# A change to a kernel

A Trainium2 kernel in Tile. Each change is traced through the code before it is run; then its result is given, and at the end why.

## The inputs

From the reference program:

~~~python
D_MODEL = 1024
BATCH = 1
SEQ = 1024
DEPTH = 1
DEC_BATCH = 1
DEC_SEQ = 2048
PAST_LEN = 128
N_META = 16
GRID_W = 64
EPS = 1e-6
NEG = -1e30
NA_HEADS = 8
NA_HEAD_DIM = 64
NA_WIDTH = NA_HEADS * NA_HEAD_DIM
NA_WIN_ROWS = 8
NA_WIN_COLS = 16
NA_QBLOCK = 16
NA_KCOLS = 32
ML_HEADS = 4
ML_HEAD_DIM = 128
ML_WIDTH = ML_HEADS * ML_HEAD_DIM
ML_CHUNK = 64
ML_CONV = 3
SPLITS = (NA_WIDTH, NA_WIDTH, NA_WIDTH, NA_WIDTH, 2 * ML_WIDTH, ML_WIDTH, ML_WIDTH, ML_WIDTH, 4 * ML_HEADS, 2 * D_MODEL)
N_IN = sum(SPLITS)
SPLIT_IDX = tuple(int(s) for s in np.cumsum(SPLITS)[:-1])
GATE_OFF = 4 * NA_WIDTH + 5 * ML_WIDTH
kernel_name = 'hybrid_na_mlstm_encoder'
_drawn_inputs = setup_inputs
def setup_inputs(seed: int = 0) -> dict:
    key = jax.random.key(seed)
    ks = jax.random.split(key, 16)
    f32 = jnp.float32
    nrm = jax.random.normal
    x_prompt = nrm(ks[0], (BATCH, SEQ, D_MODEL), f32)
    x_sample = nrm(ks[1], (DEC_BATCH, DEC_SEQ, D_MODEL), f32)
    meta_tokens = nrm(ks[2], (N_META, D_MODEL), f32)
    g_pre = 1.0 + 0.02 * nrm(ks[3], (DEPTH, D_MODEL), f32)
    w_in = nrm(ks[4], (DEPTH, D_MODEL, N_IN), f32) * (D_MODEL ** -0.5)
    b_in = 0.02 * nrm(ks[5], (DEPTH, N_IN), f32)
    fb = jnp.linspace(3.0, 6.0, ML_HEADS, dtype=f32)
    b_in = b_in.at[:, GATE_OFF + ML_HEADS:GATE_OFF + 2 * ML_HEADS].add(fb)
    b_in = b_in.at[:, GATE_OFF + 3 * ML_HEADS:GATE_OFF + 4 * ML_HEADS].add(fb)
    na_rpb = 0.1 * nrm(ks[6], (DEPTH, NA_HEADS, 2 * NA_WIN_ROWS - 1, 2 * NA_WIN_COLS - 1), f32)
    ml_conv_w = nrm(ks[7], (DEPTH, ML_CONV, 2 * ML_WIDTH), f32) * (ML_CONV ** -0.5)
    ml_head_g = 1.0 + 0.02 * nrm(ks[8], (DEPTH, ML_WIDTH), f32)
    w_a = nrm(ks[9], (DEPTH, NA_WIDTH, D_MODEL), f32) * (NA_WIDTH ** -0.5)
    w_b = nrm(ks[10], (DEPTH, ML_WIDTH, D_MODEL), f32) * (ML_WIDTH ** -0.5)
    w_out = nrm(ks[11], (DEPTH, D_MODEL, D_MODEL), f32) * (D_MODEL ** -0.5)
    g_post = 1.0 + 0.02 * nrm(ks[12], (DEPTH, D_MODEL), f32)
    return {'x_prompt': x_prompt, 'x_sample': x_sample, 'meta_tokens': meta_tokens, 'g_pre': g_pre,
            'w_in': w_in, 'b_in': b_in, 'na_rpb': na_rpb, 'ml_conv_w': ml_conv_w, 'ml_head_g': ml_head_g,
            'w_a': w_a, 'w_b': w_b, 'w_out': w_out, 'g_post': g_post}
def setup_inputs(seed=0):
    import zlib
    import numpy as np
    out = dict(_drawn_inputs(seed))
    spreads = {}
    factors = {'na_rpb': 17.943, 'ml_head_g': 13.156, 'g_post': 12.096}
    for name, (base, spread) in spreads.items():
        noise = np.random.default_rng([zlib.crc32(name.encode()), seed]).standard_normal(out[name].shape)
        drawn = base * np.exp(spread * noise) if base else spread * noise
        out[name] = __import__('jax').numpy.asarray(drawn.astype(out[name].dtype))
    for name, factor in factors.items():
        out[name] = (out[name] * factor).astype(out[name].dtype)
    return out
~~~

## The kernel

This version passes the check below. Parts that the changes do not touch are left out, as marked.

~~~python
from collections import deque
from contextlib import ExitStack
from itertools import chain
import numpy as np
import concourse.bass as bass
import concourse.tile as tile
from concourse import mybir
F32 = mybir.dt.float32
F32R = mybir.dt.float32r
I32 = mybir.dt.int32
AF = mybir.ActivationFunctionType
ALU = mybir.AluOpType
PSUM = bass.MemoryType.PSUM
DRAM = bass.MemoryType.DRAM
P = 128
TCARGS = dict(schedule_with_timeline_sim=True)
D = 1024
KT = D // P
NM = 16
# ... lines 20 to 24 left out
BIG = 1e30
# ... lines 26 to 31 left out
CB = 2
# ... lines 33 to 61 left out
def _consts():
# ... lines 63 to 91 left out
    trimask = np.where(np.stack([le, ge]), 0.0, -BIG).astype(np.float32)
    return dict(
# ... lines 94 to 96 left out
        trimask=np.ascontiguousarray(trimask.transpose(1, 0, 2)),
# ... lines 98 to 104 left out
class K:
# ... lines 106 to 147 left out
    def setup(self, ctx):
        tc, nc, i = self.tc, self.nc, self.i
        self.cp = cp = ctx.enter_context(tc.tile_pool(name="cp", bufs=1))
# ... lines 151 to 164 left out
        o = self.ones.rearrange("p (a b) -> p a b", a=1).to_broadcast([P, 4, P])
# ... lines 166 to 203 left out
    def wload(self, most=2):
# ... lines 205 to 214 left out
    def wpump(self, most=NBW, parts=1, copy=None):
        nc, wp = self.nc, self.wp
        self.wload()
        while self.wraw and self.wout < most:
# ... lines 219 to 222 left out
            if key[0] == "s":
                src = self.ssum(*key[1:]).rearrange("p a c -> p (a c)")
                self.behind(nc.scalar.activation(hi[:, :n], src, AF.Copy))
# ... lines 226 to 229 left out
            else:
                for a in range(parts):
# ... lines 232 to 234 left out
                    else:
                        nc.scalar.activation(hi[:, c], raw[:, c], AF.Copy)
# ... lines 237 to 247 left out
    def wflush(self, most=99):
# ... lines 249 to 257 left out
    def rsum(self, xs, res, first=None, pin=False):
# ... lines 259 to 274 left out
    def rdiag(self, r, xr):
        dg = xr[:, :512].rearrange("p (q t) -> p q t", q=4)
        for q in range(4):
            if q % 2:
                self.nc.scalar.activation(dg[:, q], self.ident, AF.Copy, scale=r[:, q:q + 1])
# ... lines 280 to 282 left out
    def rrows(self, dg, out, tag):
        p = self.psum(tag, [P, 512])
        self.nc.tensor.matmul(p, self.ones, dg, start=True, stop=True)
        self.nc.scalar.activation(out, p, AF.Copy)
# ... lines 287 to 290 left out
    def xsplit(self, x, xt, e, base, gpre):
        nc = self.nc
        for k in (2 * e, 2 * e + 1):
            g, v = gpre[:, k:k + 1], xt[:, k % 2]
            h = x[0][:, k, base:base + v.shape[1]]
            nc.scalar.activation(h, v, AF.Copy, scale=g)
# ... lines 297 to 311 left out
    def opening(self, xp):
# ... lines 313 to 334 left out
        g = self.gpre.rearrange("p (k a) -> p k a", a=1).to_broadcast([P, KT, NM])
        nc.vector.tensor_tensor(xm, xm, g, op=ALU.mult)
        nc.scalar.activation(x[0][:, :, :NM], xm, AF.Copy)
# ... lines 338 to 357 left out
        def rows():
# ... lines 359 to 361 left out
            nc.scalar.activation(self.rm, p[:, :NM], AF.Copy)
# ... lines 363 to 382 left out
    def build_half(self, s, t0, res):
# ... lines 384 to 395 left out
        if (s, t0) in self.XF:
# ... lines 397 to 400 left out
            for e in range(4):
                h = x[0][:, 2 * e:2 * e + 2, :512]
                self.behind(nc.scalar.activation(h, xts[e], AF.Copy))
# ... lines 404 to 437 left out
        else:
# ... lines 439 to 451 left out
            for e in range(4):
                h = x[0][:, 2 * e:2 * e + 2, :512]
                self.behind(nc.scalar.activation(h, xts[e], AF.Copy))
# ... lines 455 to 458 left out
    def xkeep(self, s, t0, x):
        where = [j for j, g in enumerate(PLAN) if g[:2] == (s, t0 // 1024 * 1024)]
        self.XF.pop((s, t0), None)
        if where[-1] - where[0] >= len(where):
            self.xkept[s, t0] = []
            for x, part in zip(x, "hl"):
# ... lines 465 to 549 left out
    def tm_unit(self, col, halves, wd):
# ... lines 551 to 560 left out
        for j, (x, s, c, n, cnt, tok) in enumerate(todo):
            st = wp.tile([P, 2, WU], F32, name="stT", bufs=4)
            pair = s and tok is not None and 2 * wd <= 512
            for a in range(cnt):
# ... lines 565 to 568 left out
                for k in range(KT):
                    wh, wl = ws[k // 4][0][:, k % 4, :], ws[k // 4][1][:, k % 4, :]
                    if tok is None:
                        both = [(p[:48, :wd], self.xmm[:, k, :], wh), (o, self.xmm[:, k, :NM], wl)]
                        for y, (out, lhs, rhs) in enumerate(both if k < KT - 1 else both[::-1]):
                            nc.tensor.matmul(out, lhs, rhs, start=k == y == 0, stop=k == KT - 1 and y == 1, skip_group_check=True)
                    else:
                        xh, xl = x[0][:, k, xs], x[1][:, k, xs]
                        nc.tensor.matmul(o, xh, wh, start=k == 0 and not (pair and a), stop=False, skip_group_check=True)
                        nc.tensor.matmul(o, xh, wl, start=False, stop=False, skip_group_check=True)
                        nc.tensor.matmul(o, xl, wh, start=False, stop=k == KT - 1, skip_group_check=True)
# ... lines 580 to 585 left out
                if tok is None:
                    nc.scalar.activation(st[:n, 1, :wd], p[32:48, :wd], AF.Copy)
# ... lines 588 to 594 left out
                elif a:
                    two = bb[:, :wd].rearrange("p (t c) -> p t c", t=1).to_broadcast([P, 2, wd])
# ... lines 597 to 635 left out
    def prebuild(self, s, t0, first=False):
# ... lines 637 to 688 left out
    def sfactor(self, u):
        nc = self.nc
        xh, xl = self.sf[u]
        for j, x in enumerate(self.staged.popleft()):
            h = xh[:, 2 * j:2 * j + 2]
            self.behind(nc.scalar.activation(h, x, AF.Copy))
# ... lines 695 to 842 left out
    def tevac(self, n, u, a):
# ... lines 844 to 848 left out
        bias = self.sbias(n, j).rearrange("p (t c) -> p t c", t=1).to_broadcast([P, 2, 256])
# ... lines 850 to 882 left out
    def smeta(self, n, u, w):
# ... lines 884 to 888 left out
        for k in range(4):
            nc.tensor.matmul(p[:48, :256], self.xmm[:, k0 + k, :], w[0][:, k], start=k == 0, stop=False, skip_group_check=True)
            nc.tensor.matmul(p[:NM, :256], self.xmm[:, k0 + k, :NM], w[1][:, k], start=False, stop=k == 3, skip_group_check=True)
        t = self.wp.tile([P, HALF], F32, name="mlow", tag="st", bufs=4)[:NM, :256]
        nc.scalar.activation(t, p[32:48, :256], AF.Copy)
        add = lambda o, x, y: nc.vector.tensor_tensor(o, x, y, op=ALU.add)
        if u == 1:
            q["M"] = self.wp.tile([P, 2, 256], F32, name="mt", tag="thT", bufs=1)[:NM]
            add(q["M"][:, 0], p[:NM, :256], t)
            nc.scalar.activation(q["M"][:, 1], q["M"][:, 0], AF.Copy)
# ... lines 899 to 921 left out
    def sstream(self, visits, nxt):
# ... lines 923 to 929 left out
        after, scaled, free = None, 0, 0
        for n, u in self.sorder(visits):
# ... lines 932 to 955 left out
            for a in range(2):
# ... lines 957 to 959 left out
                for h in range(2):
                    if tm:
                        o, xs = p[:, 256 * h:256 * h + 256], slice(256 * a + P * h, 256 * a + P * h + P)
                        for k in range(4):
                            nc.tensor.matmul(o, xh[:, k, xs], w[0][:, k], start=fresh and k == h == 0, stop=False, skip_group_check=True)
                            nc.tensor.matmul(o, xh[:, k, xs], w[1][:, k], start=False, stop=False, skip_group_check=True)
                            nc.tensor.matmul(o, xl[:, k, xs], w[0][:, k], start=False, stop=k == 3, skip_group_check=True)
                    else:
                        for k in (2 * h, 2 * h + 1):
                            self.mm3(p, w[0][:, a, k], w[1][:, a, k], xh[:, k], xl[:, k], start=fresh and k == 0, stop=k == 3, skip_group_check=True)
# ... lines 970 to 1039 left out
    def group(self, s, t0, meta, cols, reuse, nxt):
# ... lines 1041 to 1043 left out
        for j, (kind, c) in enumerate(jobs):
# ... lines 1045 to 1047 left out
            if j == 1 and s == 0:
                self.sx = ExitStack()
                self.s0 = self.sx.enter_context(self.tc.tile_pool(name="s0", bufs=1, side="right", reuse_waits="tile"))
# ... lines 1051 to 1124 left out
    def na(self, s, rts):
        tc, nc, i = self.tc, self.nc, self.i
        rows = _row_types(SEQLEN[s] // 64)
        with tc.tile_pool(name=f"na{s}{rts[0]}", bufs=1, side="right", reuse_waits="tile") as np_:
# ... lines 1129 to 1177 left out
    def na_prep(self, np_, s, rows, heads, j):
# ... lines 1179 to 1204 left out
        self.behind(nc.scalar.activation(sv[0:64], qr[0:64], AF.Copy, scale=0.125))
        yield
        nc.scalar.activation(qb[0:64], stk[0:64].bitcast(F32), AF.Copy)
        nc.vector.scalar_tensor_tensor(sv[64:128], qr[0:64], 0.125, sv[0:64].bitcast(F32), op0=ALU.mult, op1=ALU.subtract)
        self.behind(nc.scalar.activation(kd[0:64, :ns, :], kr[0:64, :ns, :], AF.Copy))
        yield
        nc.scalar.activation(kd[64:128, :ns, :], kd[0:64, :ns, :].bitcast(F32), AF.Copy)
# ... lines 1212 to 1215 left out
        self.behind(nc.scalar.activation(vt[:ks, :, 0], vv, AF.Copy))
# ... lines 1217 to 1243 left out
    def na_scale(self, np_, unit):
# ... lines 1245 to 1247 left out
        nc.scalar.activation(pr_[:, :N], pr_[:, :N], AF.Copy, scale=sm)
    def na_turn(self, np_, unit, rows):
# ... lines 1250 to 1256 left out
        nc.scalar.activation(pts[:ks, :nb, 0, :], pt[:ks, :nb], AF.Copy)
        nc.vector.tensor_tensor(pts[:ks, :nb, 1, :], pt[:ks, :nb], pts[:ks, :nb, 0, :].bitcast(F32), op=ALU.subtract)
        unit[4] = pts
    def na_out(self, np_, unit, s):
# ... lines 1261 to 1269 left out
        if cb % 2:
            yv = yg.rearrange("p (r b c) -> p b r c", r=8, b=4)[h0:h0 + 64, cb - 1:cb + 1]
            rc = lambda x: x.rearrange("p b (r c) -> p b r c", r=8)
            nc.scalar.activation(yv, rc(av[64:128, :, 0:P]), AF.Copy)
            for c in (0, P):
                nc.vector.tensor_tensor(yv, rc(av[0:64, :, c:c + P]), yv, op=ALU.add)
        if hh and cb == 3:
            nc.vector.tensor_tensor(yg, yg, zt, op=ALU.mult)
            if self.y and self.y[0] == (s, rt) and pr in self.ylate:
                _, yh, yl = self.y
                nc.scalar.activation(yh[:, pr], yg, AF.Copy)
# ... lines 1281 to 1286 left out
    def ml_gates(self, s, keep, mp, res):
# ... lines 1288 to 1291 left out
        t = lambda n, sh, dt=F32, bufs=1: mp.tile(sh, dt, name=n, bufs=bufs)
        kt = lambda n: keep.tile([P, NC_, 4], F32, name=n, bufs=1)
# ... lines 1294 to 1320 left out
        def one(d):
# ... lines 1322 to 1330 left out
            pa = self.psum("tr", [P, 512])
            nc.tensor.transpose(pa[:NR, :P], aTf, self.ident)
            aR = t("g_aR", [NR, P], bufs=2)
            nc.scalar.activation(aR, pa[:NR, :P], AF.Copy)
# ... lines 1335 to 1342 left out
            nc.scalar.activation(rg, pg[0:1, :NR], AF.Copy)
# ... lines 1344 to 1371 left out
            nc.scalar.activation(aR, aR, AF.Exp, bias=uend)
            fs = t("g_fs", [NR, 1], bufs=2)
            nc.scalar.activation(fs, uend, AF.Exp, bias=mpc)
            yield
            pu = self.psum("tr", [P, 512])
            nc.tensor.transpose(pu[:, :NR], uR, self.ident[:NR, :NR])
            em = kt(f"g_em{d}")
            nc.vector.tensor_tensor(em.rearrange("p c h -> p (c h)"), pu[:, :NR], bT.rearrange("p c h -> p (c h)"), op=ALU.subtract)
            nc.scalar.activation(em, em, AF.Exp)
            dg = t("g_dg", [NR, NR], bufs=2)
            nc.vector.tensor_scalar(dg, self.ident[:NR, :NR], fs, None, op0=ALU.mult)
            yield
            for name, x in (("e", cm), ("w", aR)):
                pe = self.psum("tr", [P, 512])
                nc.tensor.transpose(pe[:, :NR], x, self.ident[:NR, :NR])
                eT = kt(f"g_{name}T{d}")
                nc.vector.tensor_copy(eT.rearrange("p c h -> p (c h)"), pe[:, :NR])
                out[d][name] = eT
                yield
            pf = self.psum("tr", [P, 512])
            nc.tensor.matmul(pf[:, :NR], self.ones[:NR, :], dg, start=True, stop=True)
            fsb = kt(f"g_fb{d}")
            nc.vector.tensor_copy(fsb.rearrange("p c h -> p (c h)"), pf[:, :NR])
            out[d].update(a=aT, em=em, f=fsb)
        out = [{}, {}]
        both = [one(d) for d in range(2)]
        while both:
            both = [x for x in both if next(x, "end") != "end"]
            yield A_G * (1 if s else 1.5)
        res += out
    def cprep(self, s, h, is_k, a, b):
        nc = self.nc
        src = (self.MK if is_k else self.MQ)[s][h]
        p0, p1, end = NM + a if a or not is_k else 0, NM + b, NM + SEQLEN[s]
        n, e = p1 - p0, NM if p0 < NM else 0
        if s:
            both = self.wp.tile([P, D], F32, name="cpl", tag="xr", bufs=4)[:, :804].rearrange("p (a c) -> p a c", a=2)
        else:
            both = self.s0.tile([P, 2, 274], F32, name="cp", bufs=2)
        raw, c = both[:, 0], both[:, 1, :n]
        x, y = max(p0 - 1, 0), min(p1 + 1, end)
        if x > p0 - 1:
            nc.gpsimd.memset(raw[:, 0:1], 0.0)
        if y < p1 + 1:
            nc.gpsimd.memset(raw[:, n + 1:n + 2], 0.0)
        nc.sync.dma_start(raw[:, x - p0 + 1:y - p0 + 1], src[:, x:y])
        for _ in range(3 + s):
            yield
        w0 = (12 if is_k else 0) + 3 * h
        w = [self.cw[:, w0 + j:w0 + j + 1] for j in range(3)]
        self.behind(nc.scalar.activation(c, raw[:, 0:n], AF.Copy, scale=w[0]))
        yield
        for j in (1, 2):
            self.behind(nc.vector.scalar_tensor_tensor(c, raw[:, j:j + n], w[j], c, op0=ALU.mult, op1=ALU.add))
        raw = raw[:, :n]
        nc.scalar.activation(raw, c, AF.Tanh, scale=0.5 / (S_K if is_k else 0.5))
        yield
        self.behind(nc.vector.scalar_tensor_tensor(c, raw, 1.0, c, op0=ALU.add, op1=ALU.mult))
        if e:
            nc.sync.dma_start(self.KM[s][h][:, :], c[:, :e])
        x = a
        while x < b:
            y = min(b, (x // BL + 1) * BL)
            nc.sync.dma_start(self.QK[s][h][:, x // BL, int(is_k), x % BL:x % BL + y - x], c[:, e + x - a:e + y - a])
            x = y
        yield
    def cpreps(self, s, ranges):
        self.pq.extend(self.cprep(s, h, k, a, b) for a, b in ranges for k in (True, False) for h in range(4))
    def pstep(self):
        while len(self.pact) < 2 and self.pq:
            self.pact.append(self.pq.popleft())
        if self.pact:
            g = self.pact.popleft()
            if next(g, "end") != "end":
                self.pact.append(g)
    def ml(self, s):
        tc, nc = self.tc, self.nc
        T = SEQLEN[s]
        NB = T // BL
        with tc.tile_pool(name=f"mg{s}", bufs=1, side="right", reuse_waits="tile") as keep:
# ... lines 1452 to 1460 stand in the diff
            with tc.tile_pool(name=f"ml{s}", bufs=1, side="right", reuse_waits="tile") as mp, \
                 tc.tile_pool(name=f"pl{s}", bufs=1, space=PSUM) as self.pl:
                self.vas = [mp.tile([P, CB, 130], F32, name=f"va{j}") for j in range(3)]
                for va in self.vas:
                    nc.gpsimd.memset(va[:, :, 128:129], 1.0)
                    nc.gpsimd.memset(va[:, :, 129:130], 0.0)
                norms = deque()
                def step():
                    for x in tuple(norms):
                        if next(x, "end") == "end":
                            norms.remove(x)
                for h in range(4):
                    sts = {}
                    for cost in self.ml_states(mp, s, h, g, NB, sts):
                        step()
                        yield cost
                    for cost in self.ml_outputs(mp, s, h, g, NB, sts, norms):
                        step()
                        yield cost
                n = 0
                while norms:
                    for _ in range(1 + n % 2):
                        step()
                    n += 1
                    yield A_A
        self.done.add(("ml", s))
        self.small(True)
    def vload(self, mp, s, h, tok, np_, nch):
        nc = self.nc
        va = self.vas[0]
        self.vas = self.vas[1:] + [va]
        nc.sync.dma_start(va[:np_, :nch, 0:P],
                          self.MV[s][tok:tok + np_ * nch, h * P:(h + 1) * P].rearrange("(c p) f -> p c f", p=np_))
        return va
    def ml_states(self, mp, s, h, g, NB, sts):
        nc = self.nc
        seq = [(BL, NM + b * BL) for b in range(NB - 1, -1, -1)] + [(NM, 0)]
        N = len(seq)
        vas, kfs, vws = {}, {}, {}
        def load(i):
            if i < N:
                n, c0 = seq[i]
                kfs[i] = mp.tile([P, BL], F32, name="kf", tag="um", bufs=3)
                nc.sync.dma_start(kfs[i][:, :n], self.QK[s][h][:, (c0 - NM) // BL, 1, :] if c0 else self.KM[s][h][:, :])
                vas[i] = self.vload(mp, s, h, c0, min(n, P), max(1, n // P))
        def vsplit(i):
            if i < N:
                n, c0 = seq[i]
                nch, np_ = max(1, n // P), min(n, P)
                va = vas.pop(i)
                vwh = mp.tile([P, CB, 2, 130], F32R, name="vwh", tag="bh", bufs=2)
                vwl = mp.tile([P, CB, 2, 130], F32R, name="vwl", tag="bl", bufs=2)
                for j in range(nch):
                    cc = (c0 - NM) // P + 1 + j if c0 else 0
                    for d in range(2):
                        w = g[d]["w"][:np_, cc, h:h + 1]
                        nc.scalar.activation(vwh[:np_, j, d, :], va[:np_, j, :], AF.Copy, scale=w)
                        nc.vector.scalar_tensor_tensor(vwl[:np_, j, d, :], va[:np_, j, :], w,
                                                       vwh[:np_, j, d, :].bitcast(F32), op0=ALU.mult, op1=ALU.subtract)
                vws[i] = vwh, vwl
        load(0)
        load(1)
        yield A_D if h else ("fix", 10.0)
        vsplit(0)
        yield A_D
        for i in range(N):
            n, c0 = seq[i]
            nch, np_ = max(1, n // P), min(n, P)
            kf = kfs.pop(i)
            pt = self.psum("tr", [P, 4, P])
            for j in range(nch):
                nc.tensor.transpose(pt[:np_, j, :], kf[:, j * P:j * P + np_], self.ident)
            kt = mp.tile([P, CB, 2, P], F32R, name="kt", tag="qkx", bufs=2 if s else 3)
            kth, ktl = kt[:, :, 0], kt[:, :, 1]
            nc.scalar.activation(kth[:np_, :nch], pt[:np_, :nch], AF.Copy)
            nc.vector.tensor_tensor(ktl[:np_, :nch], pt[:np_, :nch], kth[:np_, :nch].bitcast(F32), op=ALU.subtract)
            load(i + 2)
            yield A_D
            vsplit(i + 1)
            yield A_D
            vwh, vwl = vws.pop(i)
            if not c0:
                pd = self.pl.tile([P, 2, 512], F32, name="pa")[:, 0]
                self.mm3(pd[:, :130], kth[:NM, 0, :], ktl[:NM, 0, :], vwh[:NM, 0, 0, :], vwl[:NM, 0, 0, :])
                nc.scalar.activation(sts[0][:, 0, 0:130], pd[:, :130], AF.Copy)
# ... lines 1546 to 1548 left out
            if b == NB - 1:
                sts[b] = mp.tile([P, CB, 260], F32, name="st", bufs=NB)
                nc.gpsimd.memset(sts[b][:, CB - 1, 130:260], 0.0)
            if b:
                sts[b - 1] = mp.tile([P, CB, 260], F32, name="st", bufs=NB)
            pds = self.pl.tile([P, CB, 512], F32, name="pa")
# ... lines 1555 to 1557 left out
            for j in range(CB - 1, -1, -1):
                cc = b * CB + j
                pd = pds[:, j]
                if cc + 1 < NB * CB:
                    nc.scalar.activation(sts[(cc + 1) // CB][:, (cc + 1) % CB, 0:130], pd[:, 0:130], AF.Copy)
# ... lines 1563 to 1566 left out
    def ml_outputs(self, mp, s, h, g, NB, sts, norms):
# ... lines 1568 to 1570 left out
        def load(b):
            if b < NB:
                t0 = b * BL
                raws[b] = mp.tile([P, 2, CB, P], F32, name="qk", bufs=2)
                nc.sync.dma_start(raws[b].rearrange("p a c t -> p a (c t)"), self.QK[s][h][:, b])
                vas[b] = self.vload(mp, s, h, NM + t0, P, CB)
                ums[b] = mp.tile([P, CB, 2, P], F32, name="um", bufs=3)
                ud = self.UD[s]
                src = bass.AP(tensor=ud.tensor, offset=ud.offset + (h * (1 + SEQLEN[s] // P) + 1 + b * CB) * 2 * P, ap=[[0, P], [1, CB * 2 * P]])
                nc.sync.dma_start(ums[b].rearrange("p c d t -> p (c d t)"), src)
        def gates(b):
            if b % 2:
                tzs[b // 2] = [mp.tile([P, 4, P], F32, name=n, tag="tz", bufs=2) for n in ("tog", "szg")]
                for x, d in zip(tzs[b // 2], (self.TO, self.SZ)):
                    nc.sync.dma_start(x, d[s][(b - 1) * BL:(b + 1) * BL, h * P:(h + 1) * P].rearrange("(c p) f -> p c f", p=P))
        def split(b):
            if b < NB:
                raw = raws.pop(b)
                if s and b % 3 == 2 and self.gpost is None:
                    z = self.wp.tile([P, D], F32R, name="qkw", tag="gain", bufs=1).rearrange("p (a c d t) -> p a c d t", a=2, c=CB, d=2)
                else:
                    z = mp.tile([P, 2, CB, 2, P], F32R, name="qkx", bufs=2 if s else 3)
                qks[b] = z
                nc.scalar.activation(z[:, :, :, 0], raw, AF.Copy)
                nc.vector.tensor_tensor(z[:, :, :, 1], raw, z[:, :, :, 0].bitcast(F32), op=ALU.subtract)
        def mask(b):
            if b < NB:
                self.behind(nc.vector.tensor_tensor(ums[b], ums[b], self.trim, op=ALU.add))
        def decay(b):
            if b < NB:
                for d in range(2):
                    for j in range(CB):
                        nc.scalar.activation(ums[b][:, j, d], ums[b][:, j, d], AF.Exp, bias=g[d]["a"][:, 1 + b * CB + j, h:h + 1])
        def values(b):
            if b < NB:
                va = vas.pop(b)
                v = vs[b] = mp.tile([P, CB, 2, 130], F32R, name="vh", bufs=1)
                nc.scalar.activation(v[:, :, 0], va, AF.Copy)
                nc.vector.tensor_tensor(v[:, :, 1], va, v[:, :, 0].bitcast(F32), op=ALU.subtract)
        def chain(b):
            if b < NB:
                for j in range(CB):
                    cc = b * CB + j
                    if cc:
                        prev = sts[(cc - 1) // CB][:, (cc - 1) % CB, 0:130]
                        now = sts[b][:, j, 0:130]
                        nc.vector.scalar_tensor_tensor(now, prev, g[0]["f"][:, cc, h:h + 1], now, op0=ALU.mult, op1=ALU.add)
        def state(b):
            if b < NB:
                cch = mp.tile([P, CB, 260], F32R, name="cch", bufs=1)
                ccl = mp.tile([P, CB, 260], F32R, name="ccl", bufs=1)
                nc.scalar.activation(f2(cch), f2(sts[b]), AF.Copy)
                nc.vector.tensor_tensor(f2(ccl), f2(sts[b]), f2(cch).bitcast(F32), op=ALU.subtract)
                cs[b] = cch, ccl
        def scores(b):
            qx, kx = qks[b][:, 0], qks[b][:, 1]
            s0 = self.psum("sc", [P, CB, 2, P])
            for j in range(CB):
                nc.tensor.matmul(s0[:, j].rearrange("p a t -> p (a t)"), kx[:, j, 0], qx[:, j].rearrange("p a t -> p (a t)"),
                                 start=True, stop=False)
                nc.tensor.matmul(s0[:, j, 0], kx[:, j, 1], qx[:, j, 0], start=False, stop=True)
            ss = mp.tile([P, CB, P], F32, name="ss", bufs=1)
            nc.scalar.activation(ss, s0[:, :, 1], AF.Copy)
            nc.vector.tensor_tensor(ss, ss, s0[:, :, 0], op=ALU.add)
            shs[b] = ss
        def weigh(b):
            ss = shs[b]
            sh = mp.tile([P, CB, 2, P], F32R, name="sh", tag="bh", bufs=2)
            sl = mp.tile([P, CB, 2, P], F32R, name="sl", tag="bl", bufs=2)
            um, f3 = ums[b], lambda x: x.rearrange("p c d t -> p (c d t)")
            both = ss.rearrange("p c (a t) -> p c a t", a=1).to_broadcast([P, CB, 2, P])
            nc.vector.tensor_tensor(um, um, both, op=ALU.mult)
            nc.scalar.activation(f3(sh), f3(um), AF.Copy)
            nc.vector.tensor_tensor(f3(sl), f3(um), f3(sh).bitcast(F32), op=ALU.subtract)
            shs[b] = sh, sl
        def back(b, j):
            sh, sl = shs[b]
            v, qx = vs[b], qks[b][:, 0]
            cch, ccl = cs[b]
            cc = 1 + b * CB + j
            pi = self.psum("tr", [P, 512])
            self.mm3(pi[:, :260], qx[:, j, 0], qx[:, j, 1], cch[:, j], ccl[:, j])
            if j == 0:
                nums[b] = mp.tile([P, CB, 2, 130], F32, name="num", bufs=1)
            num = nums[b]
            for d in range(2):
# ... lines 1657 to 1667 stand in the diff
            t0 = b * BL
            den = mp.tile([P, CB, 2], F32, name="den", bufs=2)
            nc.vector.scalar_tensor_tensor(den, num[:, :, :, 128], -1.0, num[:, :, :, 128], op0=ALU.mult, op1=ALU.max)
            for d in range(2):
                nc.vector.tensor_tensor(den[:, :, d], den[:, :, d], g[d]["em"][:, 1 + b * CB:1 + (b + 1) * CB, h], op=ALU.max)
            nc.vector.reciprocal(den, den)
            q, a = b // 2, CB * (b % 2)
            if not a:
                hbs[q] = mp.tile([P, 2 * CB, P], F32, name="hb", bufs=3)
            hb = hbs[q]
            for j in range(CB):
                o = hb[:, a + j]
                nc.scalar.activation(o, num[:, j, 0, 0:P], AF.Copy, scale=den[:, j, 0:1])
                nc.vector.scalar_tensor_tensor(o, num[:, j, 1, 0:P], den[:, j, 1:2], o, op0=ALU.mult, op1=ALU.add)
            if a:
                norms.append(self.ml_norm(mp, s, h, q, hbs.pop(q), tzs.pop(q)))
            for x in (shs, vs, qks, ums):
                x.pop(b)
        load(0)
        yield A_A
        load(1)
        yield A_A
        yield A_A
        mask(0)
        split(0)
        yield A_A
        decay(0)
        yield A_A
        for b in range(NB + 1):
            p = b - 1
            if p >= 0:
                gates(p)
            if b < NB:
                scores(b)
            yield A_A
            if p >= 0:
                back(p, 0)
            if b < NB:
                weigh(b)
            yield A_A
            split(b + 1)
            mask(b + 1)
            chain(b)
            load(b + 2)
            yield A_A
            if p >= 0:
                back(p, 1)
            values(b)
            state(b)
            yield A_A
            decay(b + 1)
            if p >= 0:
                finish(p)
            yield A_A
    def ml_norm(self, mp, s, h, q, hb, tz):
        nc = self.nc
        to, sz = tz
        nc.vector.scalar_tensor_tensor(hb, to, 1.0, hb, op0=ALU.add, op1=ALU.mult)
        bs = mp.tile([P, 4, 6], F32, name="bs", bufs=1)
        mv = mp.tile([P, 4, 2], F32, name="mv", bufs=1)
        for j in range(4):
            nc.vector.bn_stats(bs[:, j], hb[:, j])
        for j in range(4):
            nc.vector.bn_aggr(mv[:, j], bs[:, j])
        yield
        nc.vector.tensor_scalar(mv[:, :, 1], mv[:, :, 1], 4.0 * EPS, None, op0=ALU.add)
        rs = self.rsqrt8(mp, mv[:, :, 1], [P, 4])
        for _ in range(3):
            yield
        nb = mp.tile([P, 4], F32, name="nb", bufs=2)
        nc.vector.scalar_tensor_tensor(nb, mv[:, :, 0], -1.0, rs, op0=ALU.mult, op1=ALU.mult)
        for j in range(4):
            nc.scalar.activation(hb[:, j], hb[:, j], AF.Identity, bias=nb[:, j:j + 1], scale=rs[:, j:j + 1])
        nc.vector.tensor_tensor(hb, hb, sz, op=ALU.mult)
        for _ in range(12):
            yield
        pt = self.psum("tr", [P, 4, P])
        for j in range(4):
            nc.tensor.transpose(pt[:, j, :], hb[:, j], self.ident)
        nc.scalar.activation(hb, pt, AF.Copy, scale=self.hg[:, h:h + 1])
        nc.sync.dma_start(self.YB[s][h][:, 512 * q:512 * q + 512], hb.rearrange("p a b -> p (a b)"))
    def yload(self, s, b):
# ... lines 1750 to 1763 left out
        while todo or late or half is not None:
# ... lines 1765 to 1772 left out
            if todo and (step >= todo[0][1] or self.need):
                half = todo.popleft()[0]
                self.behind(nc.scalar.activation(yh[:, half], yl[:, half].bitcast(F32), AF.Copy))
# ... lines 1776 to 1781 left out
    def final(self, s, b, nxt):
# ... lines 1783 to 1804 left out
        for ft, br in order:
# ... lines 1806 to 1824 left out
            if not br:
                nc.vector.tensor_tensor(ms[0], ms[0], ms[1], op=ALU.add)
                nc.scalar.activation(mh[:, ft], ms[0], AF.Copy)
# ... lines 1828 to 1851 left out
        def prods(o, tt, w, a, fresh):
            xs = slice(tt * P, tt * P + P)
            for k in range(4):
                f, q = 4 * a + k, w[0][:, k, :]
                nc.tensor.matmul(o, mh[:, f, xs], q, start=fresh and f == 0, stop=False, skip_group_check=True)
                nc.tensor.matmul(o, mh[:, f, xs], w[1][:, k, :], start=False, stop=False, skip_group_check=True)
                nc.tensor.matmul(o, ml[:, f, xs], q, start=False, stop=f == KT - 1, skip_group_check=True)
# ... lines 1859 to 2060 left out
~~~

## The check

Each version is built for the chip and then run in the instruction-level simulator with its race detector on. The run must end, and the outputs must be finite and agree with the reference within bounds. A version can fail by a data race, a semaphore race, a deadlock, NaN or inf, wrong values, a read of memory that it has not written, or a refusal by the build. The simulator fills memory that was never written with NaN and refuses most reads of bytes that still belong to an earlier tile. Tile gives a tile its slot at its first write; tiles of one tag take their slots in the order in which the code first writes them, while other ready work may be reordered; a deadlock over slots is found when the kernel is built. The race detector takes semaphore waits and drains, with what follows from them, as order. Queue order serves between TensorE's matmuls and transposes, except in the row-tile case below; on another engine it does not order a compute instruction's write after an earlier compute instruction's read, whatever the distance. It also counts as data races, when nothing orders them, two engines on one PSUM bank and 32-partition quadrant, reads included; two matmuls from different row tiles of one tiling mode into one bank and quadrant; and two Pool instructions in which different Q7 cores both read or both write the same 16 partitions, the cores being counted from each operand's start partition. A wait on an engine's compute instruction covers its earlier compute instructions. Most reads of SBUF or PSUM bytes last written under another tensor's name are refused, padding included.

## Change 1, to the kernel above

~~~diff
--- before.py
+++ after.py
@@ -1452,9 +1452,9 @@
             with tc.tile_pool(name=f"mt{s}", bufs=1, side="right", reuse_waits="tile") as mp:
                 self.tri = keep.tile([P, 2, P], F32, name="tri")
                 nc.sync.dma_start(self.tri, self.i["tri"])
-                self.trim = keep.tile([P, CB, 2, P], F32, name="trim")
-                for j in range(CB):
-                    nc.sync.dma_start(self.trim[:, j], self.i["trimask"])
+                trim = keep.tile([P, 1, 2, P], F32, name="trim")
+                nc.sync.dma_start(trim[:, 0], self.i["trimask"])
+                self.trim = trim.to_broadcast([P, CB, 2, P])
                 g = []
                 yield from self.ml_gates(s, keep, mp, g)
             self.small(False)
@@ -1657,11 +1657,13 @@
                 nc.scalar.activation(num[:, j, d], pi[:, 130 * d:130 * d + 130], AF.Copy, scale=g[d]["e"][:, cc, h:h + 1])
             pa = self.pl.tile([P, 2, 512], F32, name="pa")
             for d in range(2):
-                nc.tensor.matmul(pa[:, d, 0:258], sh[:, j, d, :], v[:, j].rearrange("p a c -> p (a c)")[:, 0:258], start=True, stop=True, skip_group_check=True)
+                nc.tensor.matmul(pa[:, d, 0:260], sh[:, j, d, :], v[:, j].rearrange("p a c -> p (a c)"), start=True, stop=True, skip_group_check=True)
                 nc.tensor.matmul(pa[:, d, 0:130], sl[:, j, d, :], v[:, j, 0], start=False, stop=True, skip_group_check=True)
             nj = num[:, j]
-            nc.vector.tensor_tensor(nj, pa[:, :, 0:130], nj, op=ALU.add)
-            nc.vector.tensor_tensor(nj[:, :, 0:P], pa[:, :, 130:258], nj[:, :, 0:P], op=ALU.add)
+            both = mp.tile([P, 2, 130], F32, name="hl", bufs=1)
+            nc.scalar.activation(both, pa[:, :, 130:260], AF.Copy)
+            nc.vector.tensor_tensor(both, pa[:, :, 0:130], both, op=ALU.add)
+            nc.vector.tensor_tensor(nj, both, nj, op=ALU.add)
         def finish(b):
             num = nums.pop(b)
             cs.pop(b)
~~~

### Trace

1. The diff, hunk by hunk.
 - Hunk 1 (`ml`): tag `trim` in pool `keep` goes from [P, 2, 2, P] (2048 B per partition) to [P, 1, 2, P] (1024 B). Two DMAs of `trimask` become one, and `self.trim` becomes a broadcast view over the chunk dim.
 - Hunk 2a (`back`): the first matmul into `pa[:, d]` writes 260 columns instead of 258, with all of `v[:, j]` as its moving operand.
 - Hunk 2b: a new tile `both` (tag `hl`, pool `mp`, bufs=1, [P, 2, 130]). ScalarE copies `pa[:, :, 130:260]` into it, VectorE adds `pa[:, :, 0:130]` into it, and VectorE then adds it to `nj`. Two VectorE adds that read PSUM disappear.

2. Does the single DMA fill everything the view shows? `trim[:, 0]` is [P, 2, P]. `_consts` builds `trimask` by stacking two masks and transposing (1, 0, 2), so its shape is [128, 2, 128], which matches. The view's chunk step is 0 over `CB = 2`. Element (p, c, d, t) therefore reads `trim[p, 0, d, t]`, which is what both old DMAs put at c=0 and c=1. Nothing unwritten is read.

3. The reader is `nc.vector.tensor_tensor(ums[b], ums[b], self.trim, op=ALU.add)`. Its third operand has steps 0, 128, 1 and counts 2, 2, 128: three free dims, within the 3-D patterns that the Trainium skill, "DVE: scalar operands, raw-bit mode, write accounting and state across instructions", gives for the tensor-tensor layout. The step of 0 is a source step, never a destination step, so no element is written twice. Both SBUF inputs and the output start at partition 0, so no quadrant differs. `to_broadcast` is called here on the tile without a `rearrange` in front. Elsewhere it follows a `rearrange`, and a slice or a whole tile passes to the same operations (`v[:, j].rearrange`, `raws[b].rearrange`), so the tile behaves as an access pattern. Whether a tile carries the method itself is a small residue that the printed lines do not settle.

4. Lifetime of the mask: `trim` lives in `keep`, which stays open around both the `mt` pool and the `ml` pool. `mask(0)` to `mask(NB - 1)`, for each of four heads, all run inside it. The view names the same tile, so the read depends on the one DMA. For s=1 a fresh `keep` makes a fresh tile and `self.trim` is rebound before use. Any other use of `self.trim` in left-out lines cannot be seen; the printed ones are only in `mask`.

5. The wider matmul. `v` is [P, CB, 2, 130], so `v[:, j]` flattens to 260 contiguous elements, and `pa[:, d, 0:260]` is 1040 B of a 2048 B bank. Shapes agree: 260 against 260, with stationary `sh[:, j, d, :]` 128 wide. Are columns 258 and 259 of the moving operand written? `values(b)` writes `v[:, :, 0]` and `v[:, :, 1]` over all 130 columns from `va`. Columns 128 and 129 of `va` come from the memsets 1.0 and 0.0 at the start of `ml`, and `vload` writes only `0:P`, so the constants survive rotation. `v` is whole.

6. What values do the extra columns carry? Column 128 high is 1.0, which a rounding to float32r keeps; its low part is 1.0 - 1.0 = 0. Column 129 is 0 in both parts. So `pa[:, d, 258:260]` is an exact 0, provided `sh` is finite. The masked decay yields exponentials of about -1e30, that is 0, and the same `sh` already fed column 128. Adding 0 to the denominator column leaves it as it was.

7. Written bits for d=0: `start=True` clears the whole bank's bits in the four quadrants, then sets columns 0 to 259. The following matmul has `start=False` on 0:130, where the bits are set, so it accumulates. For d=1 the same happens in the second bank of `pa`. No other group is open in either bank, since `pa` has two banks to itself. The sum is high·high + low·high in 0:130 and high·low in 130:260.

8. By hand for j=0, b=0: `both[d, c]` = high·low[c] from ScalarE; then it becomes `pa[d, c] + both[d, c]` for c in 0..129; then `nj = both + nj`, with `nj` holding the inter-chunk term that ScalarE wrote for d=0 and d=1. The old code gave nj + pa[0:130] + pa[130:258] on the first 128 columns. The result is the same apart from fp32 summation order, which is far below any tolerance. The last trip, b=NB-1 and j=1, uses the same shapes. `finish` reads `num[:, :, :, 128]`, which has been updated by `both[..., 128]`.

9. Operand rules. ScalarE may read PSUM and write SBUF in F32; the pattern has two rows at a 512-element step, one per bank, starting at byte 520, a multiple of 4. The first VectorE add has one PSUM input and one SBUF input. The second has two SBUF inputs, both at partition 0. The in-place output matches its input exactly, so no shifted overlap arises.

10. Can ScalarE and VectorE meet on the banks of `pa`? VectorE's `pa[:, :, 0:130]` add reads `both`, which ScalarE's copy writes, so it waits for that copy to complete. ScalarE in turn waits for TensorE's matmuls into those banks. The next tile in the `pa` slot waits for all accessors, VectorE's last read included. Each pair of engines on a bank is thus ordered by a true dependency or a slot release.

11. The slot of `hl`, bufs=1. Its first write in `back(p, 1)` is ScalarE's copy, which needs VectorE's `nj` add from `back(p, 0)` finished. That add needs only the earlier ScalarE copy, the earlier matmuls and `num`, all earlier in code order. No instruction before the release needs anything behind the new copy, so there is no cycle. The write after a read on another engine is covered by the release wait. Within VectorE, the `both` and `nj` read-after-write chain is tracked by Tile; there is no critical section here.

12. Is there a name clash? No printed tile of `mp` has tag `hl`, and `both` in `back` shadows nothing in that function; the one in `weigh` is local to `weigh`.

13. Space. `hl` costs 2·130·4 = 1040 B, or 1056 B if rounded to 32. `trim` gives back 1024 B, and `keep` is open at the same time as `mp`. Net growth in the `ml` phase is 16 to 32 B, while the `mt` phase shrinks by 1024 B. The pools outside are left out, so the total cannot be formed. Reuse such as `bufs=2 if s else 3` and the borrowed `gain` slot hints at a tight layout, so a small chance of refusal remains.

14. Weighing: the riskiest new access is ScalarE's read of `pa[:, :, 130:260]` next to VectorE's read of the same banks. It is closed by `nc.vector.tensor_tensor(both, pa[:, :, 0:130], both, op=ALU.add)` needing ScalarE's result. Columns 258:260 are written by the widened matmul. No certain fault was met; the leftovers are the few bytes of growth and the broadcast call on a bare tile, both at build time. The forecast is that this version will most likely pass.

Verdict before the run: it passes the check (chance of passing: 84 in 100).

### Result

The version passed the check. It also gave the right result on a Trainium2 chip.

## Why change 1 passed

A near version was refused by the build:

~~~text
AssertionError: tensor_tensor: in0 and in1 cannot both be in PSUM; an instruction reads at most one non-scalar input from PSUM (copy one to SBUF first)
  line 1984, in sparse: yield from self.ml(s)
  line 1477, in ml: for cost in self.ml_outputs(mp, s, h, g, NB, sts, norms):
  line 1705, in ml_outputs: back(p, 0)
  line 1664, in back: nc.vector.tensor_tensor(both, pa[:, :, 0:130], pa[:, :, 130:260], op=ALU.add)
~~~

From that version to this one:

~~~diff
--- before.py
+++ after.py
@@ -1662,5 +1662,6 @@
             nj = num[:, j]
             both = mp.tile([P, 2, 130], F32, name="hl", bufs=1)
-            nc.vector.tensor_tensor(both, pa[:, :, 0:130], pa[:, :, 130:260], op=ALU.add)
+            nc.scalar.activation(both, pa[:, :, 130:260], AF.Copy)
+            nc.vector.tensor_tensor(both, pa[:, :, 0:130], both, op=ALU.add)
             nc.vector.tensor_tensor(nj, both, nj, op=ALU.add)
         def finish(b):
~~~

The place that could most easily break is how the two PSUM column ranges of `pa` are summed. The rule is in the build message and in the Trainium skill's PSUM page: a VectorE instruction reads at most one non-scalar input from PSUM. The near version's `nc.vector.tensor_tensor(both, pa[:, :, 0:130], pa[:, :, 130:260], op=ALU.add)` had two and was refused. By the skill page, trn2 would read the second as zeros and report nothing; that is not run.

Here `nc.scalar.activation(both, pa[:, :, 130:260], AF.Copy)` moves the high·low half to SBUF first. The add then takes `pa[:, :, 0:130]` and `both`, one PSUM input. The same line orders the two engines on the two banks of `pa`: VectorE's read needs the `both` that ScalarE writes.

The extra columns 258 and 259 hold the low parts of va's columns 128 and 129, memset to 1.0 and 0.0. The low parts are exactly 0, so the denominator column keeps its value. Columns 130:260 are all written by the matmul widened to 260. The old adds each had one PSUM input too, so the danger arises only from merging them.

The trace in hindsight. The forecast was right. Step 9 decided it ("The first VectorE add has one PSUM input and one SBUF input"), with step 10 for the shared banks and step 6 for the added columns. The recounts agree: 130·4 = 520 B offset, 2·130·4 = 1040 B for `hl`, 1024 B given back by `trim`, so 16 B net, or 32 B with `hl` rounded to 1056 B. The result settles two open doubts: `to_broadcast` on the bare tile (step 3) builds, and the pools fit (step 13). Steps 4 and 13 leaned on left-out lines for other uses of `self.trim` and for the space total, and said so. Step 14 named the bank pair as riskiest; the near version's refusal concerned the operand count that step 9 checks.

To carry over. When partial sums in PSUM are merged into one VectorE add, count its non-scalar PSUM inputs. If one half goes to SBUF through ScalarE first, check that the add reads that copy, so the two engines' reads of the bank are ordered.
